# A change to a kernel

A Trainium2 kernel in Tile. Each change is traced through the code before it is run; then its result is given, and at the end why.

## The inputs

From the reference program:

~~~python
D_MODEL = 1024
BATCH = 1
SEQ = 512
DEPTH = 2
CHUNK = 64
Q_BLOCK = 128
EPS = 1e-6
ROPE_THETA = 10000.0
SB_HEAD_DIM = 64
SB_WIDTH = D_MODEL // 2
SB_HEADS = SB_WIDTH // SB_HEAD_DIM
DF_HEAD_DIM = 64
DF_WIDTH = D_MODEL - SB_WIDTH
DF_HEADS = DF_WIDTH // (2 * DF_HEAD_DIM)
MIX_WIDTH = SB_WIDTH + DF_WIDTH
PROJ_WIDTH = 3 * SB_WIDTH + 3 * DF_WIDTH
D_FF = 4 * D_MODEL
kernel_name = "hybrid_stickbreak_diffattn_sqrelu"
_drawn_inputs = setup_inputs
def setup_inputs(seed: int = 0) -> dict:
    key = jax.random.key(seed)
    ks = jax.random.split(key, 14)
    f32 = jnp.float32
    out_scale = (2.0 * DEPTH) ** -0.5
    x = jax.random.normal(ks[0], (BATCH, SEQ, D_MODEL), f32)
    w_in = jax.random.normal(ks[1], (DEPTH, D_MODEL, PROJ_WIDTH), f32) * D_MODEL ** -0.5
    w_o = jax.random.normal(ks[2], (DEPTH, MIX_WIDTH, D_MODEL), f32) * (MIX_WIDTH ** -0.5) * out_scale
    attn_norm = 1.0 + 0.02 * jax.random.normal(ks[3], (DEPTH, D_MODEL), f32)
    subln_norm = 1.0 + 0.02 * jax.random.normal(ks[4], (DEPTH, 2 * DF_HEAD_DIM), f32)
    lam_q1 = 0.1 * jax.random.normal(ks[5], (DEPTH, DF_HEAD_DIM), f32)
    lam_k1 = 0.1 * jax.random.normal(ks[6], (DEPTH, DF_HEAD_DIM), f32)
    lam_q2 = 0.1 * jax.random.normal(ks[7], (DEPTH, DF_HEAD_DIM), f32)
    lam_k2 = 0.1 * jax.random.normal(ks[8], (DEPTH, DF_HEAD_DIM), f32)
    mlp_norm = 1.0 + 0.02 * jax.random.normal(ks[9], (DEPTH, D_MODEL), f32)
    w_ff1 = jax.random.normal(ks[10], (DEPTH, D_MODEL, D_FF), f32) * D_MODEL ** -0.5
    w_ff2 = jax.random.normal(ks[11], (DEPTH, D_FF, D_MODEL), f32) * (D_FF ** -0.5) * out_scale
    final_norm = 1.0 + 0.02 * jax.random.normal(ks[12], (D_MODEL,), f32)
    return {"x": x, "w_in": w_in, "w_o": w_o, "attn_norm": attn_norm,
            "subln_norm": subln_norm, "lam_q1": lam_q1, "lam_k1": lam_k1,
            "lam_q2": lam_q2, "lam_k2": lam_k2, "mlp_norm": mlp_norm,
            "w_ff1": w_ff1, "w_ff2": w_ff2, "final_norm": final_norm}
def setup_inputs(seed=0):
    import zlib
    import numpy as np
    out = dict(_drawn_inputs(seed))
    spreads = {}
    factors = {'attn_norm': 4.3, 'subln_norm': 8.0, 'mlp_norm': 3.566, 'final_norm': 2.888}
    for name, (base, spread) in spreads.items():
        noise = np.random.default_rng([zlib.crc32(name.encode()), seed]).standard_normal(out[name].shape)
        drawn = base * np.exp(spread * noise) if base else spread * noise
        out[name] = __import__('jax').numpy.asarray(drawn.astype(out[name].dtype))
    for name, factor in factors.items():
        out[name] = (out[name] * factor).astype(out[name].dtype)
    return out
~~~

## The kernel

This version passes the check below. Parts that the changes do not touch are left out, as marked.

~~~python
import math
from contextlib import ExitStack
import concourse.bass as bass
import concourse.tile as tile
from concourse import mybir
from concourse.masks import make_identity
from concourse._compat import with_exitstack
F32 = mybir.dt.float32
F32R = mybir.dt.float32r
BF16 = mybir.dt.bfloat16
AF = mybir.ActivationFunctionType
ALU = mybir.AluOpType
AX = mybir.AxisListType
PSUM = bass.MemoryType.PSUM
P = 128
S = 512
D = 1024
L = 2
FF = 4096
KC = D // P
FC = FF // P
GROUPS = 4
GP = FC // GROUPS // 2
EPS = 1e-6
SCALE = 0.125
NEG = -1.0e30
MMC = 0.000422
ORDER = ("d0", "d1", "d2", "d3", "s0", "s1", "s2", "s3")
LAG2, LAG3, KSB = 2, 3, 7
MTB = 1
TB = 4
WARM = 10
MAN = ()
_CTX = {}
DLY_R, DLY_D, DLY_S = 3.5, 8.0, 6.0
TAIL, ATT, DENSE, CAP = 6.0, 52.3, 139.9, 0.1
FORMS = ("11", "21", "x1", "22", "x2", "x3", "x4")
SIDE = {"11": 0, "x4": 1, "21": 2, "x3": 3, "x1": 4, "x2": 5, "22": 6}
HOME = {"11": 0, "21": 1, "x1": 0, "22": 2, "x2": 0, "x3": 1, "x4": 0}
CAME = (4, 5, 6, 7, 0, 1, 2, 3)
QUADS = ("11", "12", "22", "21")
HALVES = ("1", "2", "5", "6", "7", "3", "4")
FSLOT = {"11": 1, "21": 3, "x1": 4, "22": 3, "x2": 1, "x3": 0, "x4": 2}
SBQ, SBK, SBV, DFQ, DFK, DFV = (i * 512 for i in range(6))
def _unit_list():
    units = []
    def qk(l, cq, ck, b):
        units.append(("p", l, cq + b * P))
        units.append(("p", l, ck + b * P))
# ... lines 50 to 72 left out
_UNITS = _unit_list()
_AT = {u: i for i, u in enumerate(_UNITS)}
_RING = [i for i, u in enumerate(_UNITS) if u[0] not in "fqz" or u[0] == "z" and u[2] == "4"]
_SLOT = {u: n for n, u in enumerate(_RING)}
_VALS = [(l, c, q) for l in range(L) for c in range(2) for q in QUADS]
_QUAD = [(l, g, q, c) for l in range(L) for g in range(GROUPS) for c in range(GP // 2) for q in QUADS]
class _Weights:
    def __init__(self, nc, dram, rawp, splp):
        self.nc, self.dram, self.rawp = nc, dram, rawp
        self.loaded = self.split = self.used = self.turn = 0
        self.raw, self.tiles, self.home, self.then = {}, {}, {}, {}
        self.depth = 3
        self.free = True
        self.cap = sum(_UNITS[i][1] == 0 for i in _RING)
        self.pools = [splp]
        self.owner = {}
    def load(self, n):
        while self.loaded < min(n, self.cap):
            i = _RING[self.loaded]
            t = self.rawp.tile([P, 1024], F32, tag="raw", name=f"raw{i}")
            self.nc.sync.dma_start(t, self.dram[self.loaded])
            self.raw[i] = t
            self.loaded += 1
    def split_part(self, i, a, b):
# ... lines 97 to 99 left out
        if i not in self.tiles:
# ... lines 101 to 103 left out
            hi = self.pools[k // 2].tile([P, 1024], F32R, tag="whi", name=f"whi{i}")
            lo = self.pools[k // 2].tile([P, 1024], F32R, tag="wlo", name=f"wlo{i}")
# ... lines 106 to 108 left out
        h = nc.scalar.activation(hi[:, a:b], raw[:, a:b], AF.Copy)
        self.last = h, nc.vector.tensor_tensor(
            out=lo[:, a:b], in0=raw[:, a:b], in1=hi[:, a:b].bitcast(F32), op=ALU.subtract)
    def spot(self, i):
        n = 2 * len(self.pools) if _UNITS[i][0] in "fqoz" else 2
        return self.turn % n if self.turn < n else 0
    def do_split(self, n, ahead=None):
        while self.split < min(n, len(_UNITS)):
            i = self.split
            if ahead is not None and i > ahead and self.owner.get(self.spot(i), -1) >= ahead:
                break
            if i in _SLOT:
# ... lines 121 to 127 left out
    def next(self, kind):
        i = self.used
        assert _UNITS[i][0] in kind
        self.used += 1
        if i > 0:
            self.do_split(i + 2 * len(self.pools), i)
        return self.tiles.pop(i)
@with_exitstack
def trunk(ctx, tc, xT, w, wv, w1, w2, gains, gfin, lamv, cos, sin, out):
    nc = tc.nc
    cp = ctx.enter_context(tc.tile_pool(name="cp", bufs=1))
    wraw = ctx.enter_context(tc.tile_pool(name="wraw", bufs=3))
    wspl = ctx.enter_context(tc.tile_pool(name="wspl", bufs=2))
    edge_pool = ctx.enter_context(tc.tile_pool(name="edge", bufs=1, side="right"))
    edge_pool.tile([P, 120], F32, tag="lead2", name="lead2")
    ps = ctx.enter_context(tc.tile_pool(name="ps", bufs=2, space=PSUM))
    banks = {"t": 2, "mm": 2, "s": 3, "o": 1}
    turn = [0]
    def bank(tag, name):
        if tag == "any":
            tag = ("mm", "s", "s", "mm", "s")[turn[0] % 5]
            turn[0] += 1
        return ps.tile([P, 512], F32, tag=tag, name=name, bufs=banks[tag])
    if MAN:
        ctx.enter_context(tc.manual_schedule(engines={getattr(mybir.EngineType, e) for e in MAN}))
    W = _Weights(nc, w, wraw, wspl)
    cp.tile([P, 96], F32, tag="lead", name="lead")
    x = cp.tile([P, KC, S], F32, tag="x", name="x")
    h_hi = cp.tile([P, KC, S], F32R, tag="h_hi", name="h_hi")
    h_lo = cp.tile([P, KC, S], F32R, tag="h_lo", name="h_lo")
    ssq = cp.tile([P, S], F32, tag="ssq", name="ssq")
    rbc = ssq
    cs = cp.tile([P, 2, S], F32, tag="cs", name="cs")
    cos_t, sin_t = cs[:, 0, :], cs[:, 1, :]
    edge = cp.tile([P, S], F32, tag="edge", name="edge")
    ident = edge[:, 384:512]
    lam_sm = cp.tile([P, L, 2], F32, tag="lamsm", name="lam_sm")
    lam_ex = cp.tile([P, L, 2], F32, tag="lamex", name="lam_ex")
    g_all = cp.tile([P, 42], F32, tag="g", name="g_all")
    nc.scalar.dma_start(g_all, gains)
    raws = [wraw.tile([P, 1024], F32, tag="raw", name=f"raw{i}") for i in range(2)]
# ... lines 169 to 173 left out
    W.raw = dict(enumerate(raws))
    W.loaded = 2
    make_identity(nc, ident)
    mhalf = cp.tile([P, 4], F32, tag="mhalf", name="mhalf")
    nc.vector.memset(mhalf, -0.5)
    nc.gpsimd.memset(edge[:, 0:384], 0.0)
    prime = cp.tile([P, 1], F32, tag="prime", name="prime")
    nc.scalar.activation(prime, mhalf[:, 0:1], AF.Exp)
    zeros = edge.bitcast(BF16)
    pw = bank("t", "warm")
    for _ in range(WARM):
        nc.tensor.matmul(pw, zeros[:, 0:128], zeros[:, 128:640], start=True, stop=True)
    def gcol(which, l, c):
        i = {"attn": l * 8, "mlp": 16 + l * 8, "final": 32, "sub": 40 + l}[which] + c
        return g_all[:, i : i + 1]
    nlam = cp.tile([P, L], F32, tag="nlam", name="nlam")
    gsub = cp.tile([P, L], F32, tag="gsub", name="gsub")
    rcol = cp.tile([P, 4], F32, tag="rcol", name="rcol")
    ms = cp.tile([P, 4], F32, tag="ms", name="ms")
    fin = cp.tile([P, 24], F32, tag="fin", name="fin")
    back_col = cp.tile([P, 4], F32, tag="back", name="back_col")
    cp.tile([P, 116], F32, tag="trail", name="trail")
    def split(hi, lo, src):
        nc.scalar.activation(hi, src, AF.Copy)
        nc.vector.tensor_tensor(out=lo, in0=src, in1=hi.bitcast(F32), op=ALU.subtract)
    def make_h(c, g):
        a = nc.scalar.activation(h_hi[:, c, :], x[:, c, :], AF.Copy, scale=g)
        return a, nc.vector.scalar_tensor_tensor(
            out=h_lo[:, c, :], in0=x[:, c, :], scalar=g, in1=h_hi[:, c, :].bitcast(F32),
            op0=ALU.mult, op1=ALU.subtract)
    def add_sq(c, first, sqt, eng=nc.gpsimd):
        if first:
            return nc.scalar.activation(ssq, x[:, c, :], AF.Square), None
        sq = sqt("sq")
        s = nc.scalar.activation(sq, x[:, c, :], AF.Square)
        return s, eng.tensor_tensor(out=ssq, in0=ssq, in1=sq, op=ALU.add)
    def behind(a, b):
        tc.add_manual_dep(a.ins, b.ins.name, mybir.DependencyInfo(
            mybir.DependencyClass.NoSync, mybir.DependencyReason.DATA), reason="order")
    def rms_a(src, inv_n, col, name, floor=None):
        pt = bank("t", "rs_" + name)
        for j in range(4):
            nc.tensor.transpose(pt[:, j * P : (j + 1) * P], src[:, j * P : (j + 1) * P], ident)
        nc.vector.tensor_reduce(out=ms, in_=pt.rearrange("p (j f) -> p j f", j=4), axis=AX.X, op=ALU.add)
        if floor is None:
            nc.vector.tensor_scalar(out=ms, in0=ms, scalar1=inv_n, scalar2=EPS, op0=ALU.mult, op1=ALU.add)
        else:
            nc.vector.scalar_tensor_tensor(out=ms, in0=ms, scalar=inv_n, in1=floor, op0=ALU.mult, op1=ALU.add)
        nc.gpsimd.tensor_tensor(out=col, in0=ms, in1=mhalf, op=ALU.pow)
        return col
    def rms_b(bc, name, col, tag="t"):
        pb = bank(tag, "rb_" + name)
        for j in range(4):
            nc.tensor.transpose(pb[:, j * P : (j + 1) * P], col[:, j : j + 1].to_broadcast([P, P]), ident)
        nc.scalar.copy(bc, pb)
    def three(pt, a, b, first, last, onto=False):
        ah, al = a
        bh, bl = b
        nc.tensor.matmul(pt, ah, bh, start=first, stop=False, skip_group_check=onto)
        nc.tensor.matmul(pt, ah, bl, start=False, stop=False, skip_group_check=onto)
        nc.tensor.matmul(pt, al, bh, start=False, stop=last, skip_group_check=onto)
    def hpair(c):
        return h_hi[:, c, :], h_lo[:, c, :]
    def wpair(u, c, n=P):
        return u[0][:, c * n : (c + 1) * n], u[1][:, c * n : (c + 1) * n]
    def block(name, tag="mm"):
        pt = bank(tag, name)
        u = W.next("px")
        for c in range(KC):
            three(pt, wpair(u, c), hpair(c), c == 0, c == KC - 1)
            yield pt if c == KC - 1 else None
    def constants(a2):
        lam_in = a2.tile([P, L * 4 * 64], F32, tag="t", name="lam_in", bufs=TB)
        nc.sync.dma_start(lam_in, lamv.partition_broadcast(P))
        lam4 = lam_in.rearrange("p (l j d) -> p l j d", l=L, j=4)
        lam_pr = a2.tile([P, L, 2, 128], F32, tag="t", name="lam_pr", bufs=TB)[:, :, :, 0:64]
        for l in range(L):
            for m in range(2):
                nc.vector.tensor_mul(lam_pr[:, l, m, :], lam4[:, l, 2 * m, :], lam4[:, l, 2 * m + 1, :])
                nc.vector.tensor_reduce(out=lam_sm[:, l, m : m + 1], in_=lam_pr[:, l, m, :], axis=AX.X, op=ALU.add)
        nc.scalar.activation(lam_ex.rearrange("p l m -> p (l m)"), lam_sm.rearrange("p l m -> p (l m)"), AF.Exp)
        for l in range(L):
            li = 0.8 - 0.6 * math.exp(-0.3 * l)
            nc.vector.tensor_sub(nlam[:, l : l + 1], lam_ex[:, l, 1:2], lam_ex[:, l, 0:1])
            nc.vector.tensor_scalar_add(nlam[:, l : l + 1], nlam[:, l : l + 1], -li)
            nc.vector.tensor_scalar_mul(gsub[:, l : l + 1], gcol("sub", l, 0), 1.0 - li)
    opened_by = []
    a2 = a3 = md_hi = md_lo = fr = f2 = kept = T_hi = T_lo = F = hxs = right = None
    lo_t, hi_t = slice(0, 256), slice(256, 512)
    MOVES = {"1": (0, hi_t, 0), "2": (4, hi_t, 0), "3": (4, lo_t, 0), "4": (4, hi_t, 1), "5": (0, hi_t, 1),
             "6": (4, lo_t, 1), "7": (0, lo_t, 1)}
    def open_right(nm):
        nonlocal right, fr, f2, kept, T_hi, T_lo, F
        right = ctx.enter_context(ExitStack())
        fr = right.enter_context(tc.tile_pool(name=f"fr{nm}", bufs=1, side="right"))
        f2 = right.enter_context(tc.tile_pool(name=f"f2{nm}", bufs=2, side="right"))
        kept = [[fr.tile([P, 1024], F32, tag=f"q{k}{c}", name=f"q{k}{c}_{nm}") for c in range(2)] for k in range(3)]
        T_hi = fr.tile([P, KC, S], F32R, tag="T_hi", name=f"T_hi{nm}")
        T_lo = fr.tile([P, KC, S], F32R, tag="T_lo", name=f"T_lo{nm}")
        F = [fr.tile([P, 1024], F32, tag=f"F{n}", name=f"F{n}{nm}") for n in range(4)]
        W.pools.append(f2)
    def mover(q, cc):
        k, t, which = MOVES[q]
        a, b = ((h_hi, h_lo), (T_hi, T_lo))[which]
        return a[:, k + cc, t], b[:, k + cc, t]
    def t_part(k, t):
        split(T_hi[:, 4 * k : 4 * k + 4, t], T_lo[:, 4 * k : 4 * k + 4, t], hxs[k][:, :, t])
    def opening(n, eng=nc.vector):
        b12, b11, b22, b21 = (hxs[k][:, :, t] for k in range(2) for t in (lo_t, hi_t))
        if n == 0:
            nc.vector.tensor_sub(b11, b11, b12)
            t_part(0, hi_t)
        elif n == 1:
            nc.vector.tensor_sub(b21, b22, b21)
            nc.vector.tensor_sub(b12, b22, b12)
            nc.vector.scalar_tensor_tensor(
                out=b22, in0=b22, scalar=-1.0, in1=b11, op0=ALU.mult, op1=ALU.subtract)
            t_part(1, lo_t)
        elif n == 2:
            t_part(0, lo_t)
        elif n == 3:
            eng.tensor_add(b21, b21, b11)
            t_part(1, hi_t)
    def paced(d):
        if not W.free:
            tc.add_manual_dep(d.ins, W.last[1].ins.name, mybir.DependencyInfo(
                mybir.DependencyClass.Sync, mybir.DependencyReason.DATA), reason="turn")
    def quadv(l, q, c):
        return wv[(2 * l + c) * len(QUADS) + QUADS.index(q)]
    def fill_v(l, what, c):
        t = kept["xyz".index(what)][c]
        for q in {"y": "17", "z": "2", "x": "563"}[what]:
            W.raw[_AT[("z", l, q, c)]] = t
        paced(nc.sync.dma_start(t, quadv(l, {"y": "11", "z": "12", "x": "21"}[what], c)))
        if what == "x":
            nc.gpsimd.dma_start(t, quadv(l, "22", c), accum_op=ALU.add)
    def sum_v(l, what, c):
        t, by = kept[0][c], kept["xyz".index(what)][c]
        nc.gpsimd.tensor_tensor(out=t, in0=t, in1=by, op=ALU.add)
        if what == "y":
            nc.gpsimd.dma_start(by, quadv(l, "21", c), accum_op=ALU.add)
    def after(unit, fn, *args):
        W.then.setdefault(_AT[unit], []).append(lambda: fn(*args))
    for l in range(L):
        for c in range(2):
            after(("z", l, "5", c), sum_v, l, "y", c)
            after(("z", l, "6", c), sum_v, l, "z", c)
    for l in range(L):
        last = l == L - 1
        with ExitStack() as actx:
            upper = ExitStack()
            ap_ = actx.enter_context(tc.tile_pool(name=f"at{l}", bufs=1))
            vs = ap_.tile([P, 4, 8, P], F32R, tag="vs", name=f"vs{l}")
            vd_hi = ap_.tile([P, 4, 512], F32R, tag="vdh", name=f"vdh{l}")
            vd_lo = ap_.tile([P, 4, 512], F32R, tag="vdl", name=f"vdl{l}")
            ms_hi, ms_lo = vd_hi, vd_lo
            hxs = [ap_.tile([P, 4, S], F32, tag=t, name=f"hv{l}{t}") for t in ("mdh", "mdl")]
            if l == 0:
                open_right("v")
                for what in "yz":
                    for c in range(2):
                        fill_v(0, what, c)
                for c in range(2):
                    fill_v(0, "x", c)
                W.load(5)
                nc.sync.dma_start(cos_t, cos)
                nc.sync.dma_start(sin_t, sin)
            def tt(name):
                return a2.tile([P, S], F32, tag="t", name=name, bufs=TB)
            def parts(name):
                return a2.tile([P, 2, 2, S], F32R, tag="hl", name=name)
            def open_upper():
                nonlocal a2, a3, md_hi, md_lo
                right.close()
                W.pools.pop()
                a2 = upper.enter_context(tc.tile_pool(name=f"a2{l}", bufs=2, side="right"))
                a3 = upper.enter_context(tc.tile_pool(name=f"a3{l}", bufs=2, side="right"))
                md_hi = ap_.tile([P, 4, S], F32R, tag="mdh", name=f"mdh{l}")
                md_lo = ap_.tile([P, 4, S], F32R, tag="mdl", name=f"mdl{l}")
                if l == 0:
                    constants(a2)
            def form(c):
                return nc.gpsimd.tensor_scalar_mul(hxs[c // 4][:, c % 4, :], x[:, c, :], gcol("attn", l, c))
            if l == 0:
                for c in range(KC):
                    if c % 2 == 0:
                        for i in range(2):
                            W.split_part(i, c * P, (c + 2) * P)
                    opened = make_h(c, gcol("attn", 0, c))
                W.split = 2
                def spare(name):
                    n = turn[0] = turn[0] + 1
                    return F[2 + n // 2 % 2][:, 512 * (n % 2) : 512 * (n % 2) + 512]
                formed = [form(c) for c in range(KC)]
                squares = [add_sq(c, c == 0, spare) for c in range(KC)]
                behind(squares[0][0], opened[0])
                for a, b in zip(squares[1:], squares):
                    behind(a[0], b[0])
                behind(squares[1][1], formed[-1])
            else:
                for c in CAME:
                    form(c)
            def values():
                sums = {}
                sums["c", 0] = bank("s", f"v2{l}0")
                tags = iter(("s", "s", "o", "s", "o"))
                for q in HALVES:
                    opening({"1": 0, "2": 1, "5": 2, "7": 3}.get(q), nc.gpsimd)
                    us = [W.next("z") for c in range(2)]
                    spot = {"2": "c", "5": "b", "3": "b"}.get(q, "a")
                    k, t, which = MOVES[q]
                    hi, lo = ((h_hi, h_lo), (T_hi, T_lo))[which]
                    for r in range(2):
                        if q in "125" and (spot, r) != ("c", 0):
                            sums[spot, r] = bank(next(tags), f"v{q}{l}{r}")
                        pt = sums[spot, r]
                        hs = slice(t.start + r * P, t.start + r * P + P)
                        for c in range(4):
                            three(pt, (hi[:, k + c, hs], lo[:, k + c, hs]), wpair(us[c // 2], c % 2, 512),
                                  q in "125" and c == 0, c == 3, q not in "125")
                            yield 3 * 0.216
                        part(q, r, pt, sums)
                        if (q, r) == ("1", 0):
                            rms_a(ssq, 1.0 / D, rcol, f"a{l}")
                            nc.gpsimd.tensor_scalar_mul(back_col, rcol, -1.0)
                        if (q, r) == ("5", 0):
                            rms_b(rbc, f"a{l}", rcol)
                            nc.vector.tensor_mul(cos_t, cos_t, rbc)
                            nc.vector.tensor_mul(sin_t, sin_t, rbc)
            def part(q, r, pt, sums):
                def f(n):
                    return F[n][:, 512 * r : 512 * r + 512]
                if q == "1":
                    nc.scalar.copy(f(1), pt)
                elif q == "2":
                    nc.vector.tensor_add(f(1), f(1), pt)
                    keep_v(True, 2 + r, f(1))
                elif q == "6":
                    nc.scalar.copy(f(0), pt)
                elif q == "7":
                    nc.scalar.copy(f(2), pt)
                    nc.vector.tensor_add(f(2), f(2), sums["b", r])
                    keep_v(False, r, f(2))
                elif q == "3":
                    nc.vector.tensor_add(f(0), f(0), pt)
                    keep_v(True, r, f(0))
                elif q == "4":
                    keep_v(False, 2 + r, pt)
            def keep_v(first, tb, src):
                if first:
                    hi, lo = vd_hi[:, tb, :], vd_lo[:, tb, :]
                    r = rcol[:, tb : tb + 1]
                else:
                    hi, lo = (vs[:, tb, :, a : a + 64] for a in (0, 64))
                    src = src.rearrange("p (h e) -> p h e", h=8)
                    r = back_col[:, tb : tb + 1]
                nc.scalar.activation(hi, src, AF.Copy, scale=r)
                nc.vector.scalar_tensor_tensor(
                    out=lo, in0=src, scalar=r, in1=hi.bitcast(F32), op0=ALU.mult, op1=ALU.subtract)
            stacks = {}
            turned = {}
            dgs = {}
            heads = {}
            tops = {}
            ends = {}
            later = []
            def defer(delay, fn):
                later.append((clock[0] + delay, fn))
                later.sort(key=lambda e: e[0])
            def stack_tiles(kind, b, which):
                nm = f"{l}{kind}{b}{which}"
                out = [a2.tile([P, 2, S], F32R, tag="st" + which, name="st" + nm)]
                if which == "k":
                    out.append(a2.tile([P, 2, S], F32R, tag="kl", name="kl" + nm))
                stacks[(kind, b, which)] = out
                return out
            def move(dst, src):
                nc.sync.dma_start(dst.bitcast(F32), src.bitcast(F32))
            def evict_s(pt, kind, b, which):
                nm = f"{l}{kind}{b}{which}"
                t = tt("t" + nm)
                nc.vector.scalar_tensor_tensor(
                    out=t, in0=pt, scalar=SCALE if which == "q" else 1.0, in1=rbc, op0=ALU.mult, op1=ALU.mult)
                if which == "q":
                    heads[("hl", b)] = parts("hl" + nm)
                hl = heads[("hl", b)][:, :, "qk".index(which), :]
                split(hl[:, 0, :], hl[:, 1, :], t)
# ... lines 461 to 496 left out
            def scores(pt, st, m, i):
                wd = P * (i + 1)
                wp = max(wd, 256)
                q = st["q"][0]
                k, kl = st["k"]
                qs = slice(i * P, (i + 1) * P)
                nc.tensor.matmul(pt[:, 0:wp], q[:, m, qs], k[:, m, 0:wp], start=True, stop=False)
                nc.tensor.matmul(pt[:, 0:wp], q[:, m, qs], kl[:, m, 0:wp], start=False, stop=True)
            def s1_sb(u):
                b, m, half = u["b"], u["m"], u["half"]
                st = {w: stacks[("s", b, w)] for w in "qk"}
                u["w"] = []
                for i in (2 * half, 2 * half + 1):
# ... lines 510 to 513 left out
                    keep = a2.tile([P, S], F32, tag="ks", name="keep" + nm, bufs=KSB)
                    sig = a2.tile([P, S], F32, tag="ks", name="sig" + nm, bufs=KSB)
                    C = a3.tile([P, S + 1], F32, tag="C", name="C" + nm)
                    nc.scalar.activation(keep[:, 0:wd], pt[:, 0:wd], AF.Sigmoid, scale=-1.0)
                    ends["sig"] = nc.scalar.activation(sig[:, 0:wd], pt[:, 0:wd], AF.Sigmoid)
                    nc.gpsimd.memset(C[:, wd : wd + 1], 0.0)
                    nc.vector.tensor_tensor_scan(
                        out=C[:, 0:wd][:, ::-1], data0=keep[:, 0:wd][:, ::-1], data1=edge[:, S - wd : S][:, ::-1],
                        initial=0.0, op0=ALU.mult, op1=ALU.add)
                    nc.gpsimd.tensor_mul(sig[:, 0:wd], sig[:, 0:wd], C[:, 1 : wd + 1])
                    u["w"].append(sig)
                    yield max(wd, 256) * 2 * MMC
            def s1_df(u):
# ... lines 527 to 529 left out
                if half == 0:
                    tops[b] = a3.tile([P, 4], F32, tag="top", name=f"top{l}{b}", bufs=3)
                top = tops[b]
                for i in (2 * half, 2 * half + 1):
                    wd = P * (i + 1)
                    nm = f"{l}d{b}{i}"
                    sm = a3.tile([P, 5], F32, tag="sm", name="sm" + nm, bufs=4)
                    sums = (top[:, i : i + 1], sm[:, 2:3])
                    pr = []
                    both = bank("s", f"S{nm}") if wd <= 256 else None
                    for m in range(2):
                        pt = bank("s", f"S{nm}{m}") if both is None else both[:, 256 * m : 256 * m + 256]
                        scores(pt, st, m, i)
                        p = a2.tile([P, S], F32, tag="ks", name=f"p{nm}{m}", bufs=KSB)
                        if both is None:
                            nc.vector.memset(pt[0:64, wd - 64 : wd], NEG)
                            nc.vector.tensor_reduce(
                                out=sm[:, m : m + 1], in_=pt[:, 0:wd], axis=AX.X, op=ALU.max, negate=True)
                        elif m == 1:
                            nc.vector.memset(both.rearrange("p (m k) -> p m k", m=2)[0:64, :, wd - 64 : wd], NEG)
                            nc.vector.tensor_reduce(
                                out=sm[:, 0:2], in_=both.rearrange("p (m k) -> p m k", m=2)[:, :, 0:wd],
                                axis=AX.X, op=ALU.max, negate=True)
                        pr.append((p, pt))
                        if both is None or m == 1:
                            for mm, (pp, ss) in enumerate(pr):
                                if both is None and mm < m:
                                    continue
                                ends["exp"] = nc.scalar.activation(
                                    pp[:, 0:wd], ss[:, 0:wd], AF.Exp, bias=sm[:, mm : mm + 1],
                                    accum_out=sums[mm])
                        if m == 0 and both is None:
                            yield max(wd, 256) * 2 * MMC
                    pr = [pp for pp, _ in pr]
# ... lines 564 to 567 left out
                    nc.vector.scalar_tensor_tensor(
                        out=pr[0][:, 0:wd], in0=pr[1][:, 0:wd], scalar=sm[:, 4:5], in1=pr[0][:, 0:wd],
                        op0=ALU.mult, op1=ALU.add)
                    u["w"].append(pr[0])
                    yield max(wd, 256) * (2 if both is None else 4) * MMC
            def table(fn, last):
                a = nc.scalar.activation(prime, mhalf[:, 0:1], fn)
                behind(a, last)
            def s2(u):
                half = u["half"]
                key = (u["kind"], u["b"], u["m"])
                nm = f"{l}{u['kind']}{u['b']}{u['m']}{half}"
                if half == 0:
                    turned[key] = [a2.tile([P, 1280], F32R, tag=t, name=t + nm) for t in ("zh", "zl")]
# ... lines 582 to 590 left out
            def s3(u):
# ... lines 592 to 597 left out
                def wide(t):
                    return t.rearrange("p (r c) -> p r c", r=2)[:, :, 0:256]
# ... lines 600 to 614 left out
                if kind == "s":
                    if m == 0:
                        heads[("mt", b)] = a2.tile([P, S], F32, tag="mt", name=f"mt{l}{b}", bufs=MTB)
# ... lines 618 to 623 left out
                else:
                    os_ = a2.tile([P, S], F32, tag="mt", name=f"os{l}{b}", bufs=MTB)
# ... lines 626 to 628 left out
                    rc = a3.tile([P, 4], F32, tag="rc", name=f"rc{l}{b}")
# ... lines 630 to 641 left out
            def ok(key):
                return ready.get(key, 1e9) <= clock[0]
            late = []
            def start_norm():
                b, os_, sqo, rc = late[0]
                floor = a3.tile([P, 4], F32, tag="floor", name=f"floor{l}{b}")
                nc.vector.scalar_tensor_tensor(
                    out=floor, in0=tops[b], scalar=EPS, in1=tops[b], op0=ALU.mult, op1=ALU.mult)
                dgs[b] = rms_a(sqo, 1.0 / P, rc, f"d{l}{b}", floor)
                return 0.43
            def finish():
                b, os_, _, _ = late.pop(0)
                rb = tt(f"rb{l}{b}")
                rms_b(rb, f"d{l}{b}", dgs[b], "s")
                nc.gpsimd.tensor_mul(os_, os_, rb)
                split(md_hi[:, b, :], md_lo[:, b, :], os_)
                return 0.43
            def behind_scores(i, stage):
                n = len(units)
                if stage == 1:
                    yield start_norm()
                if 0 <= i - LAG2 < n:
                    yield from s2(units[i - LAG2])
                if stage == 2:
                    yield finish()
                if 0 <= i - LAG3 < n:
                    while not ok(("v" + units[i - LAG3]["kind"], units[i - LAG3]["b"])):
                        yield 0
                    yield from s3(units[i - LAG3])
            def attn():
                n = len(units)
                stage = 0
                for i in range(n + LAG3):
                    stage = stage + 1 if late else 0
                    rest = behind_scores(i, stage)
                    if i < n:
# ... lines 678 to 681 left out
                        for cost in front:
# ... lines 683 to 686 left out
                            while nxt == 0:
                                nxt = next(rest, None)
                                if nxt is not None:
                                    yield nxt
                    yield from rest
                    if stage == 2:
                        stage = 0
            def wo(half):
                for j in range(4):
                    u = W.next("o")
                    for dd in range(2):
# ... lines 698 to 707 left out
                        if half == 0:
# ... lines 709 to 711 left out
                            if db == 3:
                                opening(0)
                        yield 3 * 0.216
            def dense():
                pts = opened_by.pop() if l else None
                if l == 0:
                    us = [W.next("x"), W.next("x")]
# ... lines 719 to 741 left out
            spent = credit = 0.0
            live = True
            for cost in dense():
                done += cost
# ... lines 746 to 749 left out
                while live and credit > 0:
                    c = next(at, None)
                    if c is None:
                        live = False
                    elif c == 0:
# ... lines 755 to 768 left out
            hxs = [ap_.tile([P, 4, S], F32, tag=t, name=f"hx{l}{t}") for t in ("mdh", "mdl")]
            def quad1(g, q, c):
                return w1[((l * GROUPS + g) * GP // 2 + c) * len(QUADS) + QUADS.index(q)]
            def quad(g, q, c):
                return w2[((l * GROUPS + g) * GP // 2 + c) * len(QUADS) + QUADS.index(q)]
            def fill(what, g, c):
                t = homes[(what, c)] if what in "yw" else kept["x.z".index(what)][c]
                for q in {"y": "1", "z": "2", "x": "5", "w": "4"}[what] + {"y": "7", "x": "63"}.get(what, ""):
                    W.raw[_AT[("q", l, g, q, c)]] = t
                paced(nc.sync.dma_start(t, quad1(g, {"y": "11", "z": "12", "x": "21", "w": "22"}[what], c)))
                if what == "x":
                    nc.gpsimd.dma_start(t, quad1(g, "22", c), accum_op=ALU.add)
            def sum1(what, g, c):
                i = _AT[("q", l, g, "5", c)]
                t, by = W.raw[i], W.raw[_AT[("q", l, g, "1" if what == "y" else "2", c)]]
                nc.vector.tensor_add(t, t, by)
                if what == "y":
                    nc.gpsimd.dma_start(by, quad1(g, "21", c), accum_op=ALU.add)
            def fetch(g, form, c):
                t = kept[HOME[form]][c]
                W.raw[_AT[("f", l, g, form, c)]] = t
                paced(nc.sync.dma_start(t, quad(g, form, c)))
            def grow(g, form, q, c, over=None):
                t = kept[HOME[form]][c]
                if over:
                    paced(nc.sync.dma_start(t, quad(g, over, c)))
                else:
                    paced(nc.gpsimd.dma_start(t, quad(g, q, c), accum_op=ALU.add))
                    W.raw[_AT[("f", l, g, form, c)]] = t
            def then(kind, g, form, c, fn, *args):
                W.then.setdefault(_AT[(kind, l, g, form, c)], []).append(lambda: fn(*args))
            def tables():
                if not last:
                    W.cap = len(_RING)
                    W.load(W.loaded + W.depth)
                    nc.sync.dma_start(cos_t, cos)
                    nc.sync.dma_start(sin_t, sin)
                else:
                    for i, t in enumerate((cos_t, sin_t)):
                        nc.sync.dma_start(t, gfin[512 * i : 512 * i + 512].partition_broadcast(P))
                        nc.scalar.activation(t, t, AF.Copy, scale=math.sqrt(D) * (-1.0 if i else 1.0))
            for g in range(GROUPS):
                for c in range(GP // 2):
# ... lines 812 to 825 left out
                    if g + 1 < GROUPS:
                        then("q", g, "7", c, fill, "y", g + 1, c)
                        then("f", g, "x3", c, fill, "z", g + 1, c)
                        then("f", g, "x4", c, fill, "x", g + 1, c)
                    elif not last:
                        then("f", g, "22", c, fill_v, l + 1, "z", c)
                        then("f", g, "x3", c, fill_v, l + 1, "y", c)
                        then("f", g, "x4", c, fill_v, l + 1, "x", c)
                    if g + 1 == GROUPS and c:
                        then("q", g, "4", c, tables)
            W.free = True
            for what in "yzx":
                for c in range(GP // 2):
# ... lines 839 to 841 left out
        with ExitStack() as fctx:
            fp = fctx.enter_context(tc.tile_pool(name=f"ff{l}", bufs=1))
            rolls = fctx.enter_context(tc.tile_pool(name=f"ro{l}", bufs=2))
            Y = fp.tile([P, len(FORMS), 2, 512], F32, tag="Y", name=f"Y{l}")
            y = {f: Y[:, n] for n, f in enumerate(FORMS)}
            F.append(fp.tile([P, 1024], F32, tag="F4", name=f"F4{l}"))
            homes.update({("y", c): wraw.tile([P, 1024], F32, tag="raw", name=f"yw{l}{c}") for c in range(GP // 2)})
            homes["w", 0] = wraw.tile([P, 1024], F32, tag="raw", name=f"ww{l}")
# ... lines 850 to 854 left out
            def tap(q, c, pt):
                def f(n):
                    return F[n][:, 512 * c : 512 * c + 512]
                def bend(n, scale=1.0, src=None):
                    nc.scalar.activation(f(n), f(n) if src is None else src, AF.Relu, scale=scale)
                    nc.scalar.activation(f(n), f(n), AF.Square)
                if q == "1":
# ... lines 862 to 877 left out
            def roll(form):
                nm = f"{form}{l}"
                hi = rolls.tile([P, 1024], F32R, tag="Ah", name="Ah" + nm)
                lo = rolls.tile([P, 1024], F32R, tag="Al", name="Al" + nm)
                split(hi, lo, F[FSLOT[form]])
                rolled[form] = hi, lo
            def less(o, i, j):
                nc.vector.scalar_tensor_tensor(
                    out=F[o], in0=F[i], scalar=-1.0, in1=F[j], op0=ALU.mult, op1=ALU.subtract)
            fresh = set(FORMS)
            home = {(1, 0): "21", (1, 1): "22", (0, 0): "x4", (0, 1): "z" if last else "x1"}
            def place(tb, j):
                return y[home[(tb // 2, j)]][:, tb % 2, :]
            def gather(form, banks_, rs=(0, 1)):
                for r in rs:
                    o = y[form][:, r, :]
                    if form in fresh:
                        nc.scalar.copy(o, banks_[r])
                    else:
                        nc.vector.tensor_add(o, o, banks_[r])
                if 1 in rs:
                    fresh.discard(form)
            def join(to, by):
                nc.vector.tensor_add(y[to], y[to], y[by])
            def merge(to, by):
                nc.gpsimd.dma_start(
                    y[to].rearrange("p a t -> p (a t)"), y[by].rearrange("p a t -> p (a t)"), accum_op=ALU.add)
            def column(tb):
                return r2[:, tb : tb + 1]
            def turned(tb, j):
                pt = bank("t", f"xT{tb}{j}")
                for k in range(4):
                    nc.tensor.transpose(pt[:, k * P : (k + 1) * P], x[:, 4 * j + k, tb * P : (tb + 1) * P], ident)
                return pt
            def settle(tb, j):
                o = place(tb, j)
                if last:
                    nc.vector.scalar_tensor_tensor(
                        out=o, in0=o, scalar=column(tb), in1=turned(tb, j), op0=ALU.mult,
                        op1=ALU.subtract if j else ALU.add)
                else:
                    nc.scalar.activation(o, o, AF.Copy, scale=column(tb))
            def add_to(tb, j, src):
                o = place(tb, j)
                nc.vector.scalar_tensor_tensor(
                    out=o, in0=src, scalar=column(tb), in1=o, op0=ALU.mult, op1=ALU.add)
            def back(c):
                pt = bank("t", f"yT{l}{c}")
                for tb in range(4):
                    nc.tensor.transpose(pt[:, tb * P : (tb + 1) * P], place(tb, c // 4)[:, c % 4 * P : (c % 4 + 1) * P], ident)
                nc.vector.tensor_tensor(
                    out=x[:, c, :], in0=x[:, c, :], in1=pt, op=ALU.add if c < 4 else ALU.subtract)
                return make_h(c, gcol("attn", l + 1, c))
            def square(tb, j):
                nc.scalar.activation(
                    ft(f"junk{tb}{j}"), place(tb, j), AF.Square, accum_out=fin[:, 4 * tb + 4 + j : 4 * tb + 5 + j])
            def root(tb):
                m = [fin[:, 4 * tb + 4 + n : 4 * tb + 5 + n] for n in range(4)]
                nc.vector.tensor_scalar(out=m[2], in0=m[0], scalar1=m[1], scalar2=D * EPS, op0=ALU.add, op1=ALU.add)
                nc.gpsimd.tensor_tensor(out=m[3], in0=m[2], in1=mhalf[:, 0:1], op=ALU.pow)
            def weigh(tb, j, eng=nc.vector):
                o = place(tb, j)
                eng.tensor_mul(o, o, (cos_t, sin_t)[j])
            def store(tb, j, weighed):
                o = place(tb, j)
                r = fin[:, 4 * tb + 7 : 4 * tb + 8]
                if weighed:
                    nc.scalar.activation(o, o, AF.Copy, scale=r)
                else:
                    nc.vector.scalar_tensor_tensor(
                        out=o, in0=o, scalar=r, in1=(cos_t, sin_t)[j], op0=ALU.mult, op1=ALU.mult)
                nc.sync.dma_start(out[tb, :, 512 * j : 512 * j + 512], o)
            def ft(name):
                n = turn[0] = turn[0] + 1
                return F[3 + n // 2 % 2][:, 512 * (n % 2) : 512 * (n % 2) + 512]
            r2 = fin[:, 0:4]
            for g in range(GROUPS):
                end = g == GROUPS - 1
                kinds = iter(("s", "s", "s", "mm", "mm", "o"))
                for q in HALVES:
                    for c in range(GP // 2):
                        if g == 0:
                            opening({("1", 0): 1, ("2", 0): 2, ("2", 1): 3}.get((q, c)))
                        u = W.next("q")
                        spot = {"1": "a", "2": "c", "5": "b", "3": "b"}.get(q, "a")
                        if q in "125":
                            sums[(spot, c)] = bank(next(kinds), f"f{q}{l}{g}{c}")
# ... lines 965 to 970 left out
                        if (g, q, c) == (1, "1", 0):
# ... lines 972 to 974 left out
                            nc.vector.tensor_reduce(
                                out=r2, in_=ptr.rearrange("p (j f) -> p j f", j=4), axis=AX.X, op=ALU.add)
                            nc.vector.tensor_scalar(
                                out=r2, in0=r2, scalar1=1.0 / D, scalar2=EPS, op0=ALU.mult, op1=ALU.add)
                            nc.vector.reciprocal(r2, r2)
                        if c:
# ... lines 981 to 991 left out
                for f, form in enumerate(FORMS):
                    to = [bank((("s", "s"), ("s", "mm"), ("mm", "o"))[f % 3][r], f"{form}{l}{g}{r}") for r in range(2)]
                    work = [(c, i, r) for c in range(GP // 2) for i in range(2) for r in range(2)]
                    tail = end and form == "x4"
                    if tail and last:
                        work.sort(key=lambda e: e[2])
                    held = {}
                    for n, (c, i, r) in enumerate(work):
# ... lines 1000 to 1007 left out
                        if end and form == "x2" and n in (1, 3):
                            settle(2 + n // 2, 0)
                            if last:
                                square(2 + n // 2, 0)
                        if end and last and form == "x2" and n in (5, 6):
                            nc.scalar.activation(place(n - 5, 1), turned(n - 5, 1), AF.Copy, scale=-1.0)
                            if n == 6:
                                merge("z", "t")
                        if end and last and form == "x3":
                            if n == 1:
                                join("22", "x2")
                            if n in (3, 5):
# ... lines 1020 to 1022 left out
                                weigh(2 + n // 4, 0)
                        if tail and last and n == 3:
                            add_to(0, 0, to[0])
                            square(0, 0)
# ... lines 1027 to 1029 left out
                            for tb in (2, 3):
                                for j in range(2):
                                    store(tb, j, True)
                        if tail and not last and n == 5:
                            for c_ in CAME[:2]:
                                back(c_)
# ... lines 1036 to 1039 left out
                    if g == 0 and f >= 3:
                        for k in range(2 * f - 6, 2 * f - 4):
                            add_sq(k, k == 0, ft, nc.vector)
                    if end and not last and form == "x3":
                        for tb in (0, 1):
                            add_to(tb, 1, to[tb])
# ... lines 1046 to 1052 left out
                    elif form == "22":
                        merge("22", "x1")
                        if last:
                            y["z"], y["t"] = (e.rearrange("p (a t) -> p a t", a=2) for e in kept[2])
                            for tb in (0, 1):
                                nc.scalar.activation(y["t"][:, tb, :], y["x1"][:, tb, :], AF.Copy, scale=column(tb))
                    elif form == "x2":
                        join("x3", "x2")
                        if not last:
                            join("x1", "x3")
                            join("22", "x2")
                            for tb in range(4):
                                settle(tb, 1)
                    elif form == "x3":
                        if last:
                            for tb in (0, 1):
                                add_to(tb, 1, y["x3"][:, tb, :])
                                square(tb, 1)
                        for tb in (0, 1):
                            add_to(tb, 0, y["x3"][:, tb, :])
            if last:
                add_to(1, 0, to[1])
                square(1, 0)
                store(0, 0, False)
                weigh(0, 1)
                store(0, 1, True)
                weigh(1, 1, nc.gpsimd)
                root(1)
                store(1, 0, False)
                store(1, 1, True)
            else:
                us = [W.next("x"), W.next("x")]
# ... lines 1085 to 1095 left out
                squares = [add_sq(c, n == 0, ft) for n, c in enumerate(CAME)]
                behind(squares[0][0], h[0])
                for p, q in zip(squares[1:], squares):
                    behind(p[0], q[0])
                opened_by.append(pts)
        if last:
            right.close()
def _layout(inputs):
# ... lines 1104 to 1138 left out
    inv = (1.0 / (np.float32(10000.0) ** (np.arange(0, 64, 2, dtype=np.float32) / np.float32(64)))).astype(np.float32)
    ang = (np.arange(S, dtype=np.float32)[None, :] * inv[:, None]).astype(np.float64)
    cs, sn_ = np.cos(ang).astype(np.float32), np.sin(ang).astype(np.float32)
    return {
# ... lines 1143 to 1153 left out
def kernel(**inputs):
# ... lines 1155 to 1162 left out
    for name, a in laid.items():
        arrays[f"in_{name}"] = a
        args.append(nc.dram_tensor(f"in_{name}", a.shape, _mybir.dt.from_np(a.dtype), kind="ExternalInput").ap())
    args.append(nc.dram_tensor("out_xT", (4, P, D), F32, kind="ExternalOutput").ap())
# ... lines 1167 to 1171 left out
~~~

## The check

Each version is built for the chip and then run in the instruction-level simulator with its race detector on. The run must end, and the outputs must be finite and agree with the reference within bounds. A version can fail by a data race, a semaphore race, a deadlock, NaN or inf, wrong values, a read of memory that it has not written, or a refusal by the build. The simulator fills memory that was never written with NaN and refuses most reads of bytes that still belong to an earlier tile. Tile gives a tile its slot at its first write; tiles of one tag take their slots in the order in which the code first writes them, while other ready work may be reordered; a deadlock over slots is found when the kernel is built.

## Change 1, to the kernel above

~~~diff
--- before.py
+++ after.py
@@ -278,13 +278,17 @@
         return a[:, k + cc, t], b[:, k + cc, t]
     def t_part(k, t):
         split(T_hi[:, 4 * k : 4 * k + 4, t], T_lo[:, 4 * k : 4 * k + 4, t], hxs[k][:, :, t])
-    def opening(n, eng=nc.vector):
+    lead = []
+    def opening(n, eng=nc.vector, pin=None):
         b12, b11, b22, b21 = (hxs[k][:, :, t] for k in range(2) for t in (lo_t, hi_t))
         if n == 0:
-            nc.vector.tensor_sub(b11, b11, b12)
+            lead[:] = [nc.vector.tensor_sub(b11, b11, b12)]
+            if pin:
+                behind(lead[0], pin)
             t_part(0, hi_t)
         elif n == 1:
-            nc.vector.tensor_sub(b21, b22, b21)
+            a = nc.vector.tensor_sub(b21, b22, b21)
+            behind(a, lead[0])
             nc.vector.tensor_sub(b12, b22, b12)
             nc.vector.scalar_tensor_tensor(
                 out=b22, in0=b22, scalar=-1.0, in1=b11, op0=ALU.mult, op1=ALU.subtract)
@@ -292,7 +296,9 @@
         elif n == 2:
             t_part(0, lo_t)
         elif n == 3:
-            eng.tensor_add(b21, b21, b11)
+            a = eng.tensor_add(b21, b21, b11)
+            if pin:
+                behind(a, pin)
             t_part(1, hi_t)
     def paced(d):
         if not W.free:
@@ -306,7 +312,7 @@
             W.raw[_AT[("z", l, q, c)]] = t
         paced(nc.sync.dma_start(t, quadv(l, {"y": "11", "z": "12", "x": "21"}[what], c)))
         if what == "x":
-            nc.gpsimd.dma_start(t, quadv(l, "22", c), accum_op=ALU.add)
+            W.sent = nc.gpsimd.dma_start(t, quadv(l, "22", c), accum_op=ALU.add)
     def sum_v(l, what, c):
         t, by = kept[0][c], kept["xyz".index(what)][c]
         nc.gpsimd.tensor_tensor(out=t, in0=t, in1=by, op=ALU.add)
@@ -378,7 +384,8 @@
                 sums["c", 0] = bank("s", f"v2{l}0")
                 tags = iter(("s", "s", "o", "s", "o"))
                 for q in HALVES:
-                    opening({"1": 0, "2": 1, "5": 2, "7": 3}.get(q), nc.gpsimd)
+                    opening({"1": 0, "2": 1, "5": 2, "7": 3}.get(q), nc.gpsimd,
+                            {"1": W.last[1], "7": W.sent}.get(q))
                     us = [W.next("z") for c in range(2)]
                     spot = {"2": "c", "5": "b", "3": "b"}.get(q, "a")
                     k, t, which = MOVES[q]
@@ -393,10 +400,12 @@
                                   q in "125" and c == 0, c == 3, q not in "125")
                             yield 3 * 0.216
                         part(q, r, pt, sums)
-                        if (q, r) == ("1", 0):
+                        if (q, r) == ("5", 1):
                             rms_a(ssq, 1.0 / D, rcol, f"a{l}")
                             nc.gpsimd.tensor_scalar_mul(back_col, rcol, -1.0)
-                        if (q, r) == ("5", 0):
+                        if q == "6":
+                            keep_v(True, 2 + r, F[1][:, 512 * r : 512 * r + 512])
+                        if (q, r) == ("6", 1):
                             rms_b(rbc, f"a{l}", rcol)
                             nc.vector.tensor_mul(cos_t, cos_t, rbc)
                             nc.vector.tensor_mul(sin_t, sin_t, rbc)
@@ -407,7 +416,6 @@
                     nc.scalar.copy(f(1), pt)
                 elif q == "2":
                     nc.vector.tensor_add(f(1), f(1), pt)
-                    keep_v(True, 2 + r, f(1))
                 elif q == "6":
                     nc.scalar.copy(f(0), pt)
                 elif q == "7":
~~~

### Trace

1. Hunks in order.
- `opening` gains `pin` and a shared list `lead`. The n=0, 1 and 3 first operations get ordering edges. Buffers are the `hxs` halves and T_hi/T_lo.
- `fill_v` stores the accumulating DMA in `W.sent` (writes `kept[0][c]`).
- `values` passes a pin for q "1" (`W.last[1]`) and q "7" (`W.sent`).
- `rms_a` moves from ("1",0) to ("5",1), and `rms_b` from ("5",0) to ("6",1). Bank tag "t"; buffers ssq/rbc, ms, rcol, back_col, cos_t, sin_t.
- `keep_v(True, 2 + r, f(1))` moves from q "2" to q "6". It touches F[1], vd_hi/vd_lo blocks 2 and 3, and rcol columns 2 and 3.

2. Are the new names bound before use? The dictionary `{"1": W.last[1], "7": W.sent}` is evaluated at every q, so both attributes must exist at the first trip, layer 0, q "1". `W.last` is set by `self.last = h, nc.vector.tensor_tensor(` through the layer-0 `W.split_part` calls. `W.sent` is set by `for c in range(2): fill_v(0, "x", c)` in the layer-0 setup, since `what == "x"`. Both precede `values()`. `behind` is defined before `opening`. `lead[:] = [...]` mutates the list, so no nonlocal is needed.

3. Is `lead[0]` always present at n=1? In `values`, q "1" runs n=0 and q "2" runs n=1. In the feed-forward part, n=1 comes at g=0, ("1",0), and `wo` ran `opening(0)` at `db == 3` before it; the db formula is left out. Even if that were skipped, the list would still hold the element from `values`, so no index error arises. `opening(None)` matches no branch.

4. Direction and engines of the edges. `behind(a, b)` orders a after b, in the same argument order as `paced`, where the DMA is first and the split second. The edge is NoSync, so both ends should issue on one engine for it to order anything at run time.
- n=0: `nc.vector.tensor_sub` behind `W.last[1]`, a VectorE subtract. Same engine.
- n=1: VectorE behind VectorE.
- n=3 in `values`: eng is gpsimd, the pin is `nc.gpsimd.dma_start`. Same issuing queue.
- n=3 in the feed-forward part: pin is None, so no edge.

5. Does an edge stand where a real data order is needed? The n=0 add-on concerns b11 (hxs[0] upper half) against a `wlo` tile: disjoint. n=1 concerns b21 and b22 against lead's b11: disjoint. n=3 concerns b21 and b11 against `kept[0]`: disjoint. The Trainium skill states that a completed issue is not a landed DMA, but nothing in n=3 reads the DMA's bytes. The z units that read `kept[0]` get their order from Tile's own tracking.

6. Can the pins close a cycle? Each edge points to an instruction already traced. A split, however, can wait for a slot whose previous owner's matmuls are traced later.
- Take layer 0, q "1". `next` calls `do_split(i + 2 * len(self.pools), i)`, two pools, so 4 units are live. The last split may take the place of an earlier x unit. The x matmuls are in the left-out part of `dense`, and they have no use for hxs or T through the printed operands (`hpair` is h_hi/h_lo).
- Could z "1" or "2" matmuls matter? `MOVES["1"] = (0, hi_t, 0)` and `"2": (4, hi_t, 0)` have which=0, so they read h, not T. The first T reader is "5". Hence a pinned split waiting on x, "1" or "2" matmuls does not wait on `opening(0)`.
- Layer 1: the two x units are taken at the end of layer 0's feed-forward, and only `pts` is handed on, so their matmuls are traced there. The pinned split is free of layer 1's opening.

7. Can the `W.sent` pin stall GpSimd? The accumulation DMA waits on the sync DMA into `kept[0][c]`. For layer 1 that fill is hung on the "x4" unit of the last group and waits for old readers of `kept[0]`, all layer-0 work. `opening(3)` at q "7" of layer 1 comes after them and feeds only T_part (1, hi). Nothing in the DMA needs it: backward only.

8. rcol before its readers. New trace order with HALVES "1","2","5","6","7","3","4": `rms_a` at ("5",1) writes rcol, then back_col. First reader now is `keep_v(True, 2, ...)` at ("6",0), one trip later; ("6",1) reads column 3. "7" and "4" read back_col; "3" reads rcol columns 0 and 1. Was any reader left before ("5",1)? Part "1" only copies, part "2" now only adds, "5" has no branch. None remains.

9. Does F[1] survive from "2" to "6"? Part "6" writes `f(0)`, "7" writes `f(2)`, "3" updates `f(0)`. The `spare` scratch is F[2] and F[3]; `ft` is F[3] and F[4]. No write to F[1] falls between the add at "2" and the new read; the half index 512*r matches `f(1)` for the same r.

10. rbc aliases ssq. `rms_a` reads ssq at ("5",1); `rms_b` writes rbc at ("6",1), still after it. Who needs rbc, cos_t and sin_t? `evict_s` uses rbc and a tile from a2, opened in `open_upper`, which closes `right`; `values` still uses F and the split pool there, so the evictions come later. The squares into ssq that this `rms_a` reads are all traced before `values`.

11. PSUM. Tags "s" have 3 banks: c0, a0, a1; "o" takes c1. For "5", b0 needs a fourth "s" and b1 a second "o". Those wait for the c banks' last reader, `nc.vector.tensor_add(f(1), f(1), pt)` at "2". The removed `keep_v` read f(1) from SBUF, so removing it drops no bank wait; it even frees VectorE from rcol there. The "t" banks: two tiles, `rms_a` and `rms_b`, against two slots, both with prompt readers.

12. Does delaying rms hold anything that rms itself needs? rcol needs PE transposes of ssq, then VectorE, then GpSimd pow. GpSimd's neighbours `sum_v` and `opening(3)` depend on splits and openings, none on rcol. At "6", keep_v waits on rcol; the "6" matmuls do not. No loop. Shapes and operands are as before: SBUF `src` [128,512], scalar [128,1], legal on ScalarE and VectorE.

13. Weighing. Values are algebraically the same, every moved reader follows its writer, and each edge is backward and on one queue. The riskiest item is the pin to `W.last[1]`, whose split may wait for a weight slot; it is closed by `MOVES["1"]` and `MOVES["2"]` reading h rather than T. What remains open is the left-out start of `dense`. The forecast is a pass.

Verdict before the run: it passes the check (chance of passing: 86 in 100).

### Result

The version passed the check.

## Why change 1 passed

A near version read memory that it had not written, or went out of bounds:

~~~text
RuntimeError: Attempt to read data for sbuf tensor rcol_122 (id: 21) accessed memory that's uninitialized
~~~

From that version to this one:

~~~diff
--- before.py
+++ after.py
@@ -404,4 +404,6 @@
                             rms_a(ssq, 1.0 / D, rcol, f"a{l}")
                             nc.gpsimd.tensor_scalar_mul(back_col, rcol, -1.0)
+                        if q == "6":
+                            keep_v(True, 2 + r, F[1][:, 512 * r : 512 * r + 512])
                         if (q, r) == ("6", 1):
                             rms_b(rbc, f"a{l}", rcol)
@@ -415,5 +417,4 @@
                 elif q == "2":
                     nc.vector.tensor_add(f(1), f(1), pt)
-                    keep_v(True, 2 + r, f(1))
                 elif q == "6":
                     nc.scalar.copy(f(0), pt)
~~~

It could most easily have broken at the readers of `rcol`. The change moves `rms_a(ssq, 1.0 / D, rcol, f"a{l}")` from ("1",0) to ("5",1), and `HALVES` runs "1","2","5","6","7","3","4". The old kernel called `keep_v(True, 2 + r, f(1))` in part "2", after ("1",0); that earlier write protected it. With the write moved, the "2" call would come first.

This version removes that call and adds `if q == "6": keep_v(True, 2 + r, F[1][:, 512 * r : 512 * r + 512])`, so columns 2 and 3 are read only after ("5",1). F[1] still holds the sum: part "6" writes `f(0)`, and no other part writes `f(1)` between the add at "2" and the new read.

The near version differs only in those lines: it kept the call at "2" with `rms_a` late. Its message, `rcol_122` uninitialized, names the tensor but not the reader. The reader is `keep_v` in part "2" of layer 0, since the repair moved only that call and passed; its ScalarE and VectorE operations both take an `rcol` column as scalar.

The rule comes from the code's order and the check's stated refusal of unwritten reads: Tile tracks accesses in traced order, and cannot order a read behind a write traced later. The pins point only to earlier-traced instructions.

The trace in hindsight. Step 8 decided it, with step 9 for F[1]. Step 8 is false in "First reader now is `keep_v(True, 2, ...)`": `nc.gpsimd.tensor_scalar_mul(back_col, rcol, -1.0)` reads `rcol` first, directly after `rms_a`; the order still holds.

Step 6 rests on left-out lines of `split_part`, `do_split`, `dense` and the end of layer 0's feed-forward for which slot the pinned split takes and where layer 1's x matmuls are traced. Step 10 rests on the unprinted call of `open_upper`, and step 3 on the unprinted db formula, though its fallback does not need it. The pass settles the deadlock doubt for these pins in the build and simulator; it settles nothing about a chip.

To carry over. When a change moves the producer of a small per-partition statistic later in a traced loop, list every reader in loop order and check that each one comes after the producer's new place, and that the buffer it scales is still intact.
